# A change to a kernel

A Trainium2 kernel in Tile. Each change is traced through the code before it is run; then its result is given, and at the end why.

## The inputs

From the reference program:

~~~python
D_MODEL = 1024
BATCH = 1
SEQ = 1024
DEPTH = 1
SB_HEADS = 8
SB_HEAD_DIM = 128
SB_WIDTH = SB_HEADS * SB_HEAD_DIM
SB_BLOCK = 128
GDN_HEADS = 8
GDN_HEAD_DIM = 128
GDN_WIDTH = GDN_HEADS * GDN_HEAD_DIM
GDN_CONV = 4
GDN_CHUNK = 64
PEER_HEADS = 8
PEER_N_KEYS = 128
PEER_N_EXPERTS = PEER_N_KEYS * PEER_N_KEYS
PEER_D_KEY = 256
PEER_HALF = PEER_D_KEY // 2
PEER_TOPK = 16
PEER_TOKEN_BLOCK = 128
IN_WIDTH = 3 * SB_WIDTH + 3 * GDN_WIDTH + GDN_WIDTH + 2 * GDN_HEADS + 2 * D_MODEL
EPS = 1e-6
kernel_name = "hybrid_stickbreak_gdn_peer_block"
_drawn_inputs = setup_inputs
def setup_inputs(seed: int = 0) -> dict:
    key = jax.random.key(seed)
    ks = jax.random.split(key, 20)
    f32 = jnp.float32
    nrm = lambda k, shape, scale: jax.random.normal(k, shape, f32) * scale
    gain = lambda k, shape: 1.0 + 0.02 * jax.random.normal(k, shape, f32)
    dt = jnp.exp(jax.random.uniform(ks[7], (DEPTH, GDN_HEADS), f32, np.log(1e-3), np.log(1e-1)))
    return {
        "x": jax.random.normal(ks[0], (BATCH, SEQ, D_MODEL), f32),
        "mix_norm_w": gain(ks[1], (DEPTH, D_MODEL)),
        "w_in": nrm(ks[2], (DEPTH, D_MODEL, IN_WIDTH), D_MODEL ** -0.5),
        "sb_q_norm_w": gain(ks[3], (DEPTH, SB_HEAD_DIM)),
        "sb_k_norm_w": gain(ks[4], (DEPTH, SB_HEAD_DIM)),
        "gdn_conv_w": nrm(ks[5], (DEPTH, GDN_CONV, 3 * GDN_WIDTH), GDN_CONV ** -0.5),
        "gdn_a_log": jnp.log(jax.random.uniform(ks[6], (DEPTH, GDN_HEADS), f32, 1.0, 16.0)),
        "gdn_dt_bias": dt + jnp.log(-jnp.expm1(-dt)),
        "gdn_out_norm_w": gain(ks[8], (DEPTH, GDN_HEAD_DIM)),
        "w_branch_sb": nrm(ks[9], (DEPTH, SB_WIDTH, D_MODEL), SB_WIDTH ** -0.5),
        "w_branch_gdn": nrm(ks[10], (DEPTH, GDN_WIDTH, D_MODEL), GDN_WIDTH ** -0.5),
        "w_out": nrm(ks[11], (DEPTH, D_MODEL, D_MODEL), D_MODEL ** -0.5),
        "ffn_norm_w": gain(ks[12], (DEPTH, D_MODEL)),
        "peer_w_q": nrm(ks[13], (DEPTH, D_MODEL, PEER_HEADS * PEER_D_KEY), D_MODEL ** -0.5),
        "peer_keys1": nrm(ks[14], (DEPTH, PEER_HEADS, PEER_N_KEYS, PEER_HALF), PEER_HALF ** -0.5),
        "peer_keys2": nrm(ks[15], (DEPTH, PEER_HEADS, PEER_N_KEYS, PEER_HALF), PEER_HALF ** -0.5),
        "peer_u": nrm(ks[16], (DEPTH, PEER_N_EXPERTS, D_MODEL), D_MODEL ** -0.5),
        "peer_v": nrm(ks[17], (DEPTH, PEER_N_EXPERTS, D_MODEL), PEER_TOPK ** -0.5),
    }
def setup_inputs(seed=0):
    import zlib
    import numpy as np
    out = dict(_drawn_inputs(seed))
    spreads = {}
    factors = {'mix_norm_w': 2.896,
     'sb_q_norm_w': 7.777,
     'sb_k_norm_w': 7.49,
     'gdn_out_norm_w': 4.96,
     'ffn_norm_w': 24.874}
    for name, (base, spread) in spreads.items():
        noise = np.random.default_rng([zlib.crc32(name.encode()), seed]).standard_normal(out[name].shape)
        drawn = base * np.exp(spread * noise) if base else spread * noise
        out[name] = __import__('jax').numpy.asarray(drawn.astype(out[name].dtype))
    for name, factor in factors.items():
        out[name] = (out[name] * factor).astype(out[name].dtype)
    return out
~~~

## The kernel

This version passes the check below. Parts that the changes do not touch are left out, as marked.

~~~python
from contextlib import ExitStack, contextmanager
import numpy as np
import concourse.bass as bass
import concourse.tile as tile
from concourse import mybir
F32 = mybir.dt.float32
F32R = mybir.dt.float32r
BF16 = mybir.dt.bfloat16
I32 = mybir.dt.int32
U32 = mybir.dt.uint32
AF = mybir.ActivationFunctionType
OP = mybir.AluOpType
# ... lines 13 to 15 left out
P = 128
D = 1024
S = 1024
H = 8
TH = 512
NTB = TH // P
GT = 32
# ... lines 23 to 28 stand in the diff
C_BA = 7168
C_GS, C_GG = 7184, 8208
# ... lines 31 to 36 stand in the diff
        yield
        self.tc.cur_priority -= n
    def acts(self, ins):
        self.tc.stamp_issue_order_token(ins.ins, f"acttab{self.tok}")
    def back_to_exp(self):
        self.acts(self.nc.scalar.preload_act_table_set("natural_log_exp_and_others"))
        self.tok += 1
    def split(self, hi, lo, src, scale=None):
# ... lines 45 to 51 stand in the diff
    def mm3(self, out, l, r, first, last):
        mm = self.nc.tensor.matmul
        mm(out, l[0], r[0], start=first, stop=False)
        mm(out, l[0], r[1], start=False, stop=False)
        mm(out, l[1], r[0], start=False, stop=last)
    def rsqrt(self, out, x, pool, n):
# ... lines 58 to 60 left out
        nc.scalar.activation(a, a, AF.Exp, scale=-0.5)
# ... lines 62 to 64 left out
        nc.vector.tensor_scalar(b, b, -0.5, 1.5, op0=OP.mult, op1=OP.add)
        nc.vector.tensor_tensor(out, a, b, op=OP.mult)
    def load_w(self, src, c0, n=CB):
        hi = self.wp.tile([P, KD, n], F32R, name="w_hi")
        lo = self.wp.tile([P, KD, n], F32R, name="w_lo")
        for k0 in range(0, KD, 4):
            raw = self.wraw.tile([P, 4, n], F32, name="w_raw")
            self.nc.sync.dma_start(raw, src[k0 * P:(k0 + 4) * P, c0:c0 + n].rearrange("(k p) n -> p k n", p=P))
            for k in range(k0, k0 + 4, 2):
                self.split(hi[:, k:k + 2], lo[:, k:k + 2], raw[:, k - k0:k - k0 + 2])
        return hi, lo
# ... lines 76 to 84 left out
    def consts(self, cp, cg, cm, tp):
        nc, i = self.nc, self.i
        jp = tp.tile([P, P], I32, name="jp")
        nc.gpsimd.iota(jp, pattern=[[1, P]], base=0, channel_multiplier=-1)
        self.ident = cp.tile([P, P], F32, name="ident")
        nc.vector.tensor_scalar(self.ident, jp, 0.0, None, op0=OP.is_equal)
        self.identr = cm.tile([P, P], F32R, name="identr")
        nc.vector.tensor_scalar(self.identr, jp, 0.0, None, op0=OP.is_equal)
        self.strict = cm.tile([P, P], BF16, name="strict")
# ... lines 94 to 101 stand in the diff
        nc.vector.tensor_scalar(self.ntri, jp, 0.0, -1.0, op0=OP.is_le, op1=OP.mult)
        self.nones = cm.tile([P, P], F32R, name="nones")
        nc.vector.tensor_scalar(self.nones, jp, 1000.0, -1.0, op0=OP.is_le, op1=OP.mult)
        self.ones = cm.tile([P, P], F32, name="ones")
# ... lines 106 to 115 left out
        self.lev = []
        for l in range(7):
            m = cm.tile([P, P], BF16, name=f"lev{l}")
            nc.vector.tensor_single_scalar(jj, pp, l, op=OP.logical_shift_right)
            nc.vector.tensor_scalar(m, jj, 1.0, -1.0, op0=OP.is_equal, op1=OP.mult)
            nc.vector.tensor_tensor(m, m, self.strict, op=OP.mult)
            self.lev.append(m)
        def col(name, src, n):
            t = cm.tile([P, n], F32, name=name)
            nc.sync.dma_start(t, src)
            return t
        self.qw = col("qw", i["sb_q_norm_w"].rearrange("o p -> p o"), 1)
        nc.vector.tensor_scalar(self.qw, self.qw, float(P) ** -0.5, None, op0=OP.mult)
        self.kw = col("kw", i["sb_k_norm_w"].rearrange("o p -> p o"), 1)
        self.gow = col("gow", i["gdn_out_norm_w"].rearrange("o p -> p o"), 1)
        self.convw = cm.tile([P, 4, 24], F32, name="convw")
        for t in range(4):
            nc.sync.dma_start(self.convw[:, t], i["gdn_conv_w"][0, t].rearrange("(k p) -> p k", p=P))
        self.dtb = cm.tile([P, H], F32, name="dtb")
# ... lines 135 to 143 left out
        rows = tp.tile([P, 4], F32, name="rows")
# ... lines 145 to 192 left out
                ps2 = self.pmm.tile([P, 2, 2, P], F32, name="mm")
# ... lines 194 to 210 left out
            ps = self.pmm.tile([P, NTB, P], F32, name="mm")
# ... lines 212 to 218 left out
                ps2 = self.pmm.tile([P, 2, CB], F32, name="mm")
# ... lines 220 to 222 left out
    def sb_attend(self, half, head, q, kts, vs):
        nc, pool, mm = self.nc, self.ch, self.nc.tensor.matmul
        nb = len(kts)
        po = self.pc.tile([P, TH], F32, name="pc")
        pc = self.pc.tile([P, TH], F32, name="pc")
        for j in reversed(range(nb)):
            rel = j - (nb - NTB)
# ... lines 230 to 232 left out
            first, last = j == nb - 1, j == 0
# ... lines 234 to 237 left out
            nc.scalar.activation(t[:, c0:], t[:, c0:], AF.Exp, scale=-1.0)
            nc.scalar.activation(t[:, c0:], t[:, c0:], AF.Ln, bias=1.0)
            nc.vector.scalar_tensor_tensor(t[:, c0:], pz[:, c0:], 0.0, t[:, c0:], op0=OP.max, op1=OP.add)
            if diag:
                nc.vector.tensor_tensor(t[:, c0:d1], t[:, c0:d1], self.strict, op=OP.mult)
            hi = pool.tile([P, TH], F32R, name="sb_hi", bufs=3)
            lo = pool.tile([P, TH], F32R, name="sb_lo", bufs=3)
            self.split(hi[:, c0:], lo[:, c0:], t[:, c0:])
            mm(pz[:, c0:], self.ntri, hi[:, c0:], start=False, stop=True, skip_group_check=True)
            mm(pz[:, c0:], self.ntri, lo[:, c0:], start=False, stop=True, skip_group_check=True)
            if diag:
                mm(pz[:, c0:d1], self.identr, self.negr_strict, start=False, stop=True, skip_group_check=True)
            a = pool.tile([P, TH], F32, name="sb_a", bufs=3)
            if diag:
                nc.scalar.activation(a[:, c0:d1], pz[:, c0:d1], AF.Exp)
            if d1 < TH:
                nc.scalar.copy(a[:, d1:], pc[:, d1:])
                nc.vector.tensor_tensor(a[:, d1:], pz[:, d1:], a[:, d1:], op=OP.add)
                nc.scalar.activation(a[:, d1:], a[:, d1:], AF.Exp)
            mm(po[:, c0:], vs[j], a[:, c0:], start=first, stop=True, skip_group_check=True)
# ... lines 258 to 263 stand in the diff
    def sb_proj(self, half, hx, pair):
        nc = self.nc
        B = self.qkv.tile([P, 8, TH], F32, name="qkv")
# ... lines 267 to 291 left out
    def mixers(self, half, hx):
        tp = lambda name, bufs: self.tc.tile_pool(name=name, bufs=bufs, reuse_waits="tile")
        with self.tc.tile_pool(name="pj", bufs=2, side="right", reuse_waits="tile") as self.pj, tp("qkv", 2) as self.qkv, \
                tp("gg", 1) as gg:
            nxt = self.sb_proj(half, hx, 0)
            with tp("sc", 2) as self.ch:
                for pair in range(H // 2):
                    cur = nxt
                    with self.later(2000):
                        if pair < H // 2 - 1:
                            nxt = self.sb_proj(half, hx, pair + 1)
                        else:
                            G = self.gdn_gates(half, hx, gg)
# ... lines 305 to 316 left out
    def gdn_gates(self, half, hx, pool):
# ... lines 318 to 320 left out
        ps = self.pmm.tile([P, TH], F32, name="mm")[0:16]
# ... lines 322 to 325 left out
        ps = self.pmm.tile([P, NTB, 16], F32, name="mm")
# ... lines 327 to 336 left out
        nc.scalar.activation(e, e, AF.Exp, scale=-1.0)
        nc.scalar.activation(e, e, AF.Ln, bias=1.0)
        nc.vector.scalar_tensor_tensor(a, a, 0.0, e, op0=OP.max, op1=OP.add)
        nc.vector.tensor_tensor(g, a, self.nega[:, None, :].to_broadcast([P, NTB, H]), op=OP.mult)
        ps2 = self.pmm.tile([P, 2, n], F32, name="mm")
        nc.tensor.matmul(ps2[:, 0], self.tri_incl, f(g), start=True, stop=True)
        nc.tensor.matmul(ps2[:, 1], self.ones, f(g), start=True, stop=True)
        G = {"beta": beta}
        G["gc"], G["ngc"], G["wk"], G["eg"], G["egl"] = t("gc"), t("ngc"), t("wk"), t("eg"), t("egl")
        nc.vector.tensor_copy(f(G["gc"]), ps2[:, 0])
        nc.vector.tensor_scalar(f(G["ngc"]), ps2[:, 0], -1.0, None, op0=OP.mult)
# ... lines 348 to 354 left out
    def gdn_proj(self, half, hx, pair):
        nc, pool = self.nc, self.pj
        B = self.qkv.tile([P, 8, TH], F32, name="qkv")
        for n, col in enumerate((C_GQ, C_GK, C_GV, C_GZ)):
            w = self.load_w(self.i["w_in"][0], col + pair * CB)
            for h in range(2):
                ps = self.pmm.tile([P, TH], F32, name="mm")
# ... lines 362 to 365 left out
                else:
                    blk = n * H + pair * 2 + h
                    x = pool.tile([P, 2 * TH], F32, name="pj")[:, 0:3 + TH]
                    nc.vector.tensor_copy(x[:, 0:3], self.halo[:, blk])
                    nc.scalar.copy(x[:, 3:], ps)
                    nc.vector.tensor_copy(self.halo[:, blk], x[:, TH:TH + 3])
                    cw = lambda t: self.convw[:, t, blk:blk + 1]
                    nc.scalar.activation(y, ps, AF.Copy, scale=cw(3))
                    for t in range(3):
                        nc.vector.scalar_tensor_tensor(y, x[:, t:t + TH], cw(t), y, op0=OP.mult, op1=OP.add)
        self.acts(nc.scalar.activation(B, B, AF.Silu))
        self.back_to_exp()
        return [{nm: B[:, 2 * n + h] for n, nm in enumerate("qkvz")} for h in range(2)]
    def gdn_head(self, half, head, G, r):
        nc, pool, mm = self.nc, self.ch, self.nc.tensor.matmul
# ... lines 381 to 383 left out
        col = lambda nm, c: G[nm][:, c, head:head + 1]
        W = lambda nm, **kw: pool.tile([P, NTB, P], F32, name=nm, **kw)
# ... lines 386 to 388 left out
        for a, src in enumerate((qT, kT)):
            sq = W("g_TN").rearrange("p a b -> p (a b)")
            nc.scalar.activation(sq, src, AF.Square)
            for c in range(NTB):
                mm(pn2[:, a * 4 + c:a * 4 + c + 1], tb_sl(sq, c), self.ones[:, 0:1], start=True, stop=True)
        T = lambda nm: pool.tile([P, NTB], F32, name=nm)
        nrm = pool.tile([P, 8], F32, name="g_nrm")
        nc.vector.tensor_scalar(nrm, pn2, EPS, None, op0=OP.add)
        tq, tk = nrm[:, 0:4], nrm[:, 4:8]
        rk, rho, r2, br2, brr = T("g_rk"), T("g_rho"), T("g_r2"), T("g_br2"), None
        self.rsqrt(rk, tk, pool, NTB)
        nc.vector.tensor_tensor(rho, rk, tk, op=OP.mult)
# ... lines 401 to 412 stand in the diff
        MT = W("g_MT")
        for c in range(NTB):
            nc.vector.scalar_tensor_tensor(MT[:, c], pk[:, c], br2[:, c:c + 1], dec[:, c], op0=OP.mult, op1=OP.mult)
        M = W("g_M")
        p3 = pg()
# ... lines 418 to 429 stand in the diff
            lev = odd(self.lev[l])
            p4 = pg()
            for c in range(NTB):
                nc.tensor.transpose(p4[:, c], TT[:, c], self.ident)
            nc.scalar.copy(TN, p4)
            p5 = pg()[:, 0:2].rearrange("p c d -> p (c d)").rearrange("p (c d) -> p c d", c=NTB)
            for c in range(NTB):
                mm(p5[:, c], M[:, c], odd(TT[:, c]), start=True, stop=True)
            n = lev.shape[1]
            r4 = lambda a: a.rearrange("p c (b s) -> p c b s", s=1 << l)
            nc.vector.tensor_tensor(r4(X), r4(p5), lev[:, None].to_broadcast([P, NTB, n, 1 << l]), op=OP.mult)
            p6 = pg()[:, 0:2].rearrange("p c d -> p (c d)").rearrange("p (c d) -> p c d", c=NTB)
            for c in range(NTB):
# ... lines 443 to 448 stand in the diff
        at = W("g_at", bufs=1)
        nc.vector.tensor_tensor(at, pq, dec, op=OP.mult)
        kn, vn = W("g_kn", bufs=1), W("g_vn", bufs=1)
        p1 = pg()
        for c in range(NTB):
            nc.tensor.transpose(p1[:, c], tb_sl(kT, c), self.ident)
        for c in range(NTB):
            nc.scalar.activation(kn[:, c], p1[:, c], AF.Copy, scale=col("wk", c))
        p2 = pg()
        for c in range(NTB):
            nc.tensor.transpose(p2[:, c], tb_sl(vT, c), self.ident)
        for c in range(NTB):
            nc.scalar.activation(vn[:, c], p2[:, c], AF.Copy, scale=rho[:, c:c + 1])
        St = self.state[:, head]
        o = dec
        for c in range(NTB):
# ... lines 465 to 468 left out
            nc.vector.scalar_tensor_tensor(R, ps[:, 0], col("neg_eg", c), vn[:, c], op0=OP.mult, op1=OP.add)
            o1 = pool.tile([P, P], F32, name="g_o1")
            nc.scalar.activation(o1, ps[:, 1], AF.Copy, scale=col("eg", c))
            ps = self.pc.tile([P, P], F32, name="pc")
            mm(ps, TT[:, c], R, start=True, stop=True)
            u = pool.tile([P, P], F32, name="g_u")
            nc.scalar.activation(u, ps, AF.Copy, scale=br2[:, c:c + 1])
            ps = self.pc.tile([P, 2, P], F32, name="pc")
            mm(ps[:, 0], kn[:, c], u, start=True, stop=True)
# ... lines 478 to 483 stand in the diff
            nc.scalar.activation(jk, o[:, c], AF.Square, accum_out=m[:, c:c + 1])
        t2, fr = T("g_t2"), T("g_fr")
# ... lines 486 to 492 stand in the diff
        ot = sz
        nc.vector.scalar_tensor_tensor(ot, f(p7), self.gow, sz, op0=OP.mult, op1=OP.mult)
        nc.sync.dma_start(self.o_gdn[half][head], ot)
    def gate_logits(self, half, hx):
        nc = self.nc
        for br, gcol in enumerate((C_GS, C_GG)):
            for c in range(D // CB):
                w = self.load_w(self.i["w_in"][0], gcol + c * CB)
                for j in range(2):
                    ps = self.pmm.tile([P, TH], F32, name="mm")
                    self.proj_T(ps, w, hx, j)
# ... lines 504 to 509 stand in the diff
        for br, (osrc, wname) in enumerate(((self.o_sb, "w_branch_sb"), (self.o_gdn, "w_branch_gdn"))):
            o = [pool.tile([P, KD, TH], F32R, name=f"o{a}") for a in range(2)]
            for h in range(H):
                raw = pool.tile([P, TH], F32, name="o_raw", bufs=3)
                nc.sync.dma_start(raw, osrc[half][h])
                self.split(o[0][:, h], o[1][:, h], raw)
            for c in range(D // CB):
                wb = self.load_w(self.i[wname][0], c * CB)
                for j in range(2):
# ... lines 519 to 522 left out
                    pb = self.pmm.tile([P, TH], F32, name="mm")
                    self.proj_T(pb, wb, o, j)
                    if br == 0:
                        nc.vector.tensor_tensor(part[:, k], pb, th, op=OP.mult)
                    else:
# ... lines 528 to 533 stand in the diff
        for tb in range(NTB):
            t0 = half * TH + tb * P
            nc.sync.dma_start(x2[:, tb], self.i["x"][0, t0:t0 + P, :])
        for c in range(D // CB):
            w = self.load_w(self.i["w_out"][0], c * CB)
            for tb in range(NTB):
                if tb % 2 == 0:
                    ps2 = self.pmm.tile([P, 2, CB], F32, name="mm")
# ... lines 542 to 547 stand in the diff
        for t, nm in enumerate(("peer_keys1", "peer_keys2")):
            raw = kp.tile([P, H, P], F32, name="kraw", bufs=2)
            nc.sync.dma_start(raw, self.i[nm][0].rearrange("h n d -> n h d"))
            for h0 in range(0, H, 4):
                ps = self.pzt([P, 4, P])
                for h in range(4):
                    nc.tensor.transpose(ps[:, h], raw[:, h0 + h], self.ident)
                nc.scalar.copy(kt[:, h0:h0 + 4, t], ps)
        nc.sync.dma_start(self.keys_d, kt)
    def ffn_norm(self, half, x2, hx, pool):
        nc = self.nc
        wrow = pool.tile([P, D], F32, name="ffnw")
        nc.sync.dma_start(wrow, self.i["ffn_norm_w"].to_broadcast([P, D]))
        for tb in range(NTB):
            h2 = self.norm_T(hx, x2[:, tb], wrow, tb, pool)
            nc.sync.dma_start(self.h2_d[half * NTB + tb], h2)
            nc.sync.dma_start(self.x2_d[half * NTB + tb], x2[:, tb])
# ... lines 565 to 567 left out
    def norm_T(self, hx, x, wrow, tb, pool):
# ... lines 569 to 572 left out
        nc.vector.tensor_scalar(ss, ss, 1.0 / D, EPS, op0=OP.mult, op1=OP.add)
# ... lines 574 to 576 left out
        for k0 in range(0, KD, 4):
            ps = self.pzt([P, 4, P])
            for k in range(4):
                nc.tensor.transpose(ps[:, k], h[:, (k0 + k) * P:(k0 + k + 1) * P], self.ident)
            self.split(*[a[:, k0:k0 + 4, tb * P:(tb + 1) * P] for a in hx], ps)
# ... lines 582 to 589 left out
    def route(self, half, hx, pool):
        nc, mm = self.nc, self.nc.tensor.matmul
        K = 16
        v = [self.rb.tile([P, 2, H, K], F32, name="r_v", bufs=4) for _ in range(NTB)]
        ix = [self.rb.tile([P, 2, H, K], U32, name="r_ix", bufs=4) for _ in range(NTB)]
        for h in range(H):
            w = self.load_w(self.i["peer_w_q"][0], h * CB)
            q = []
            for t in range(2):
                ps = self.pmm.tile([P, TH], F32, name="mm")
                self.proj_T(ps, w, hx, t)
                qt = pool.tile([P, TH], F32, name="r_q", bufs=3)
                nc.scalar.copy(qt, ps)
                q.append(qt)
            for tb in range(0, NTB, 2):
# ... lines 605 to 608 left out
                           start=True, stop=True)
                s = pool.tile([P, 2, 2, P], F32, name="r_s", bufs=2)
                nc.scalar.copy(s, ps)
# ... lines 612 to 617 stand in the diff
        K = 16
        blk = half * NTB + tb
        B3 = [P, H, K]
        pool = self.rb
        cand = pool.tile([P, H, P], F32, name="r_scr")[:, :, 0:112]
        nc.vector.tensor_tensor(cand[:, :, 0:64].rearrange("p h (i j) -> p h i j", j=16),
                                v[:, 0, :, 0:4, None].to_broadcast([P, H, 4, 16]),
                                v[:, 1, :, None, :].to_broadcast([P, H, 4, 16]), op=OP.add)
        nc.vector.tensor_tensor(cand[:, :, 64:112].rearrange("p h (i j) -> p h i j", j=4),
                                v[:, 0, :, 4:16, None].to_broadcast([P, H, 12, 4]),
                                v[:, 1, :, None, 0:4].to_broadcast([P, H, 12, 4]), op=OP.add)
        cv = pool.tile(B3, F32, name="r_cv")
        c = pool.tile(B3, U32, name="r_c")
        for h in range(H):
            self.top16(cv[:, h], c[:, h], cand[:, h])
        g = self.gate[blk].rearrange("p (h k) -> p h k", k=K)
        nc.vector.tensor_tensor(g, cv, cv[:, :, 0:1].to_broadcast(B3), op=OP.subtract)
        nc.scalar.activation(g, g, AF.Exp)
        gs = pool.tile([P, H], F32, name="r_gs")
        nc.vector.tensor_reduce(gs, g, axis=AX.X, op=OP.add)
# ... lines 638 to 655 stand in the diff
                                       op0=OP.mult, op1=OP.add)
        HH = H // 2
        B4 = [P, HH, K, K]
        e = []
        for t in range(2):
            et = T(f"r_f{'ab'[t]}")
            for h0 in (0, HH):
                hs = slice(h0, h0 + HH)
                oh = pool.tile([P, D], F32, name="r_scr").rearrange("p (h k j) -> p h k j", h=HH, k=K)
                nc.vector.tensor_tensor(oh, tab[:, t, hs, None, :].to_broadcast(B4),
                                        fi[t][:, hs, :, None].to_broadcast(B4), op=OP.subtract)
                nc.vector.tensor_reduce(et[:, hs], oh, axis=AX.X, op=OP.min, apply_absolute_value=True)
            e.append(et)
        if blk in self.ef:
            for t in range(2):
                nc.vector.tensor_scalar(self.ef[blk][t].rearrange("p (h k) -> p h k", k=K), e[t], 256.0, None, op0=OP.mult)
            return
        x = self.expert[blk].rearrange("p (h k) -> p h k", k=K)
        nc.vector.scalar_tensor_tensor(e[0], e[0], float(P), e[1], op0=OP.mult, op1=OP.add)
        nc.vector.tensor_scalar(x, e[0], 256.0, None, op0=OP.mult)
    def gate_consts(self, pool):
        nc = self.nc
        self.R = pool.tile([P, GT, P], F32R, name="gt_R")
        nc.vector.tensor_tensor(self.R, self.sel[:, :, None].to_broadcast([P, GT, P]),
                                self.selv[:, None, :].to_broadcast([P, GT, P]), op=OP.mult)
        self.L = [pool.tile([P, P], F32R, name=f"gt_L{a}") for a in range(2)]
        for L in self.L:
            nc.vector.tensor_scalar(L, self.iota128, 0.0, 1.0, op0=OP.mult, op1=OP.add)
    def gate_table(self, n, blk, pool):
        nc, mm = self.nc, self.nc.tensor.matmul
        ps = self.pzt([P, 2, P])
        for a, src in enumerate((self.ef[blk][0], self.gate[blk])):
# ... lines 688 to 692 left out
        nc.vector.tensor_scalar(er[:, 0], self.ef[blk][1], -64.0, None, op0=OP.add)
        nc.vector.tensor_tensor(er[:, 1], er[:, 0].bitcast(F32), er[:, 0].bitcast(F32), op=OP.mult)
        R = 8
        for c in range(P // GT):
            L = self.L[c % 2]
            for a in range(2):
                nc.sync.dma_start(L[a * GT:(a + 1) * GT].bitcast(F32), er[c * GT:(c + 1) * GT, a].bitcast(F32))
            stg = pool.tile([P, P, GT], F32, name="gt_stg", bufs=2)
            for t0 in range(0, GT, R):
                t1 = c * GT + t0
                B = [P, R, P]
                o1 = pool.tile(B, F32, name="gt_o1", bufs=3)
                nc.vector.tensor_tensor(o1, self.iota128[:, None, :].to_broadcast(B),
                                        tr[:, 0, t1:t1 + R, None].to_broadcast(B), op=OP.is_equal)
                o2 = pool.tile(B, F32, name="gt_o2", bufs=3)
                gated = t1 // R % 2 == 0
                for u0 in range(0, R, 4):
                    pd = self.pz.tile([P, 4, P], F32, name="pz1")
                    mm(pd, L[0:3 * GT], self.R[0:3 * GT, t0 + u0:t0 + u0 + 4], start=True, stop=True)
                    if gated:
                        for u in range(4):
                            t = t1 + u0 + u
                            nc.scalar.activation(o2[:, u0 + u], pd[:, u], AF.Relu, scale=tr[:, 2, t:t + 1],
                                                 bias=tr[:, 1, t:t + 1])
                    else:
                        nc.scalar.activation(o2[:, u0:u0 + 4], pd, AF.Relu, scale=-1.0, bias=1.0)
                if not gated:
                    nc.vector.tensor_tensor(o1, o1, tr[:, 1, t1:t1 + R, None].to_broadcast(B), op=OP.mult)
                for u0 in range(0, R, 4):
                    pg = self.pc.tile([P, 4, P], F32, name="pc")
# ... lines 723 to 728 stand in the diff
        nb = len(blks)
        W = nb * P
# ... lines 731 to 737 stand in the diff
            up = pool(name="up", bufs=2)
            def prep(e1):
                raw = up.tile([P, D], F32, name="u_raw")
                nc.sync.dma_start(raw, U[e1 * P:(e1 + 1) * P, :])
                ut = [up.tile([P, KD, P], F32R, name=f"ut{a}") for a in range(2)]
                for k0 in range(0, KD, 4):
                    ps = self.pz.tile([P, 4, P], F32, name="pz0")
                    for k in range(4):
                        nc.tensor.transpose(ps[:, k], raw[:, (k0 + k) * P:(k0 + k + 1) * P], self.ident)
                    self.split(ut[0][:, k0:k0 + 4], ut[1][:, k0:k0 + 4], ps)
                return ut
            uts, acts, A, gts, Vs = [prep(0)], [], [], [], []
            def scores():
                e1 = len(acts)
                if e1 + 1 < NE1:
                    uts.append(prep(e1 + 1))
                ut = uts[e1]
                ps = self.pmm.tile([P, W], F32, name="mm")
# ... lines 756 to 760 left out
                act = up.tile([P, W], F32, name="u_act", bufs=NA)
                nc.scalar.activation(act, ps, AF.Gelu)
                acts.append(act)
            def weigh(vp):
                e1 = len(A)
# ... lines 766 to 772 stand in the diff
                self.split(a2[0], a2[1], act)
                A.append(a2)
            def values(vp):
                k = len(Vs)
# ... lines 777 to 786 stand in the diff
            with self.tc.tile_pool(name="gt", bufs=1, reuse_waits="tile") as gt:
                self.gate_consts(gt)
                for n, blk in enumerate(blks):
                    if blk >= NTB:
                        routes[blk - NTB]()
                    self.gate_table(n, blk, gt)
                    for e1 in range(PRE * n // nb, PRE * (n + 1) // nb):
                        scores()
            with self.later(20000):
                for blk in range(NTB, S // P):
                    if blk not in blks:
                        routes[blk - NTB]()
            gctx.close()
# ... lines 800 to 813 stand in the diff
                    ps = [self.pc.tile([P, 512], F32, name="pc") if n % 2 else self.pz.tile([P, 512], F32, name="pz1")
                          for n in range(nb)]
                for n in range(nb):
                    self.mm3(ps[n], [a[:, n * P:(n + 1) * P] for a in A[g * G + q]], Vs[k], q == 0, q == G - 1)
# ... lines 818 to 833 stand in the diff
        nc = self.nc
        n = H * 16
        self.row_bufs = [(self.gp, f"gb_row{k}") for k in range(4)]
        turn = 0
        for blk in blks:
            h2 = self.gp.tile([P, D], F32, name="gb_h2", bufs=1)
            nc.sync.dma_start(h2, self.h2_d[blk])
            act = self.gp.tile([P, n], F32, name="gb_act")
            ix = self.expert[blk]
            acc = None
            for p in range(2 * n):
                if p == n:
                    self.acts(nc.scalar.activation(act, act, AF.Gelu))
                    self.back_to_exp()
                    nc.vector.tensor_tensor(act, act, self.gate[blk], op=OP.mult)
                    acc = self.gp.tile([P, D], F32, name="gb_h2", bufs=1)
                    nc.sync.dma_start(acc, self.x2_d[blk])
                pool, name = self.row_bufs[turn % len(self.row_bufs)]
# ... lines 852 to 855 left out
                                             in_offset=bass.IndirectOffsetOnAxis(ap=ix[:, q:q + 1], axis=0))
                if p < n:
                    i = nc.vector.scalar_tensor_tensor(r, r, 1.0, h2, op0=OP.mult, op1=OP.mult, accum_out=act[:, q:q + 1])
# ... lines 859 to 873 stand in the diff
        if x2_in is None:
            self.mixers(half, hx)
            with tp("mo") as mo:
                mg = new_h()
                self.merge(half, mg, mo)
        hb = st.enter_context(tp("hb"))
        with tp("rt") as rt:
            with tp("fn") as fn:
# ... lines 882 to 884 left out
                if x2_in is None:
# ... lines 886 to 890 left out
            with tp("rq") as rq:
                routes = self.route(half, hf, rq)
                if half == 0 and x2_in is None:
# ... lines 894 to 897 left out
def block_kernel(tc, ins, out, x2_in=None, dense_blks=(2, 3, 6, 7), G=8):
    b = Block(tc, ins, out)
    b.dense_blks = list(dense_blks)
    nc = tc.nc
    with ExitStack() as ctx:
# ... lines 903 to 909 left out
        b.gl_d = [[[dr.tile([P, TH], F32, name=f"gl{a}{c}_{h}") for h in range(KD)] for c in range(2)] for a in range(2)]
        b.hd_d = {n: [dr.tile([P, KD, P], F32, name=f"hd{n}_{a}") for a in range(2)] for n in b.dense_blks if n < NTB}
        b.g_d = dr.tile([len(b.dense_blks) * P // GT, P, P, GT], F32, name="g_d")
        b.h2_d = [dr.tile([P, D], F32, name=f"h2d{a}") for a in range(S // P)]
        b.x2_d = [dr.tile([P, D], F32, name=f"x2d{a}") for a in range(S // P)]
# ... lines 915 to 923 left out
        with ExitStack() as rctx:
            right = lambda name, bufs: rctx.enter_context(tc.tile_pool(name=name, bufs=bufs, side="right"))
            cm = right("cm", 1)
# ... lines 927 to 930 left out
            with tc.tile_pool(name="ctmp", bufs=1) as tp:
                b.consts(cp, cg, cm, tp)
                hx = new_h()
                if x2_in is None:
                    b.norm_in(0, hx, tp)
                b.keys_T(tp)
            with ExitStack() as st:
                hf, hx, routes = b.half(0, hx, new_h, st, x2_in)
                with b.later(1000):
                    routes[0]()
                with b.later(6000):
# ... lines 942 to 952 stand in the diff
def kernel(**inputs):
    import concourse.bacc as bacc
    from concourse.bass_utils import run_bass_kernel_spmd
    nc = bacc.Bacc("TRN2", target_bir_lowering=False, num_devices=1)
    arrays, ins = {}, {}
    for name in _INS:
        a = np.ascontiguousarray(inputs[name])
        arrays[name] = a
        ins[name] = nc.dram_tensor(name, a.shape, mybir.dt.from_np(a.dtype), kind="ExternalInput").ap()
    out = nc.dram_tensor("out", (1, S, D), F32, kind="ExternalOutput").ap()
    with tile.TileContext(nc) as tc:
        block_kernel(tc, ins, out)
    return run_bass_kernel_spmd(nc, [arrays], core_ids=[0]).results[0]["out"]
~~~

## The check

Each version is built for the chip and then run in the instruction-level simulator with its race detector on. The run must end, and the outputs must be finite and agree with the reference within bounds. A version can fail by a data race, a semaphore race, a deadlock, NaN or inf, wrong values, a read of memory that it has not written, or a refusal by the build. The simulator fills memory that was never written with NaN and refuses most reads of bytes that still belong to an earlier tile. Tile gives a tile its slot at its first write; tiles of one tag take their slots in the order in which the code first writes them, while other ready work may be reordered; a deadlock over slots is found when the kernel is built.

## Change 1, to the kernel above

~~~diff
--- before.py
+++ after.py
@@ -23,6 +23,7 @@
 KD = D // P
 CB = 256
 EPS = 1e-6
+PACE = dict(sb=1.1, gdn=1.8, logits=2.5, merge=4.0, out=1.5, route=1.0, table=0, dense=5.0)
 NEG = -1e30
 C_Q, C_K, C_V = 0, 1024, 2048
 C_GQ, C_GK, C_GV, C_GZ = 3072, 4096, 5120, 6144
@@ -31,6 +32,7 @@
 class Block:
     def __init__(self, tc, ins, out):
         self.tc, self.nc, self.i, self.out, self.tok, self.turn = tc, tc.nc, ins, out, 0, 0
+        self.rows, self.due = None, 0.0
     @contextmanager
     def later(self, n):
         self.tc.cur_priority += n
@@ -45,7 +47,7 @@
         nc = self.nc
         if scale is None:
             nc.scalar.copy(hi, src)
-            self.last = nc.vector.tensor_tensor(lo, src, hi.bitcast(F32), op=OP.subtract)
+            nc.vector.tensor_tensor(lo, src, hi.bitcast(F32), op=OP.subtract)
         else:
             nc.scalar.activation(hi, src, AF.Copy, scale=scale)
             nc.vector.scalar_tensor_tensor(lo, src, scale, hi.bitcast(F32), op0=OP.mult, op1=OP.subtract)
@@ -94,8 +96,9 @@
         nc.vector.tensor_scalar(self.strict, jp, 0.0, None, op0=OP.is_gt)
         self.tri_incl = cm.tile([P, P], F32, name="tri_incl")
         nc.vector.tensor_scalar(self.tri_incl, jp, 0.0, None, op0=OP.is_ge)
-        self.neg_excl = cm.tile([P, P], BF16, name="neg_excl")
-        nc.vector.tensor_scalar(self.neg_excl, jp, 0.0, NEG, op0=OP.is_lt, op1=OP.mult)
+        self.negr_excl = cm.tile([P, NTB, P], F32R, name="negr_excl")
+        for c in range(NTB):
+            nc.vector.tensor_scalar(self.negr_excl[:, c], jp, 0.0, NEG, op0=OP.is_lt, op1=OP.mult)
         self.negr_strict = cm.tile([P, P], F32R, name="negr_strict")
         nc.vector.tensor_scalar(self.negr_strict, jp, 0.0, NEG, op0=OP.is_le, op1=OP.mult)
         self.ntri = cm.tile([P, P], F32R, name="ntri")
@@ -258,6 +261,7 @@
             if not last:
                 mm(pc[:, c0:], self.nones, hi[:, c0:], start=first, stop=True, skip_group_check=True)
                 mm(pc[:, c0:], self.nones, lo[:, c0:], start=False, stop=True, skip_group_check=True)
+            self.gather("sb")
         o = pool.tile([P, TH], F32, name="sb_a", bufs=3)
         nc.scalar.copy(o, po)
         nc.sync.dma_start(self.o_sb[half][head], o)
@@ -401,12 +405,13 @@
         nc.vector.reciprocal(r2, tk)
         nc.vector.tensor_tensor(br2, r2, G["beta"][:, :, head], op=OP.mult)
         px = pg()
-        for c in range(NTB):
-            mm(px[:, c], col("gc", c).to_broadcast([P, P]), self.ident, start=True, stop=True)
+        mm(f(px), self.identr, f(self.negr_excl), start=True, stop=True)
+        for c in range(NTB):
+            mm(px[:, c], col("gc", c).to_broadcast([P, P]), self.ident, start=False, stop=True,
+               skip_group_check=True)
         dec = W("g_dec")
-        nc.vector.tensor_tensor(dec, px, self.neg_excl[:, None, :].to_broadcast([P, NTB, P]), op=OP.add)
-        for c in range(NTB):
-            nc.scalar.activation(dec[:, c], dec[:, c], AF.Exp, bias=col("ngc", c))
+        for c in range(NTB):
+            nc.scalar.activation(dec[:, c], px[:, c], AF.Exp, bias=col("ngc", c))
         pk = pg()
         for c in range(NTB):
             mm(pk[:, c], tb_sl(kT, c), tb_sl(kT, c), start=True, stop=True)
@@ -418,12 +423,14 @@
         for c in range(NTB):
             nc.tensor.transpose(p3[:, c], MT[:, c], self.ident)
         nc.scalar.copy(M, p3)
-        lev = lambda l: self.lev[l][:, None, :].to_broadcast([P, NTB, P])
-        X, TT = MT, W("g_TT")
-        nc.vector.tensor_tensor(X, MT, lev(0), op=OP.mult)
-        nc.vector.tensor_tensor(TT, X, self.ident[:, None, :].to_broadcast([P, NTB, P]), op=OP.add)
-        TN = W("g_TN")
-        X = X[:, 0:2].rearrange("p c d -> p (c d)").rearrange("p (c d) -> p c d", c=NTB)
+        TT, TN = W("g_TT"), W("g_TN")
+        nc.scalar.copy(TT, self.ident[:, None, :].to_broadcast([P, NTB, P]))
+        odd = lambda a: a.rearrange("p (b o s) -> p b o s", o=2, s=1)[:, :, 1, 0]
+        o3 = lambda a: a.rearrange("p c (b o) -> p c b o", o=2)[:, :, :, 1]
+        to = o3(TT)
+        nc.vector.tensor_tensor(to, o3(MT), odd(self.lev[0])[:, None].to_broadcast([P, NTB, P // 2]), op=OP.mult)
+        nc.vector.tensor_tensor(to, to, odd(self.ident)[:, None].to_broadcast([P, NTB, P // 2]), op=OP.add)
+        X = MT[:, 0:2].rearrange("p c d -> p (c d)").rearrange("p (c d) -> p c d", c=NTB)
         for l in range(1, 7):
             odd = lambda a: a.rearrange("p (b o s) -> p b o s", o=2, s=1 << l)[:, :, 1]
             cmp = lambda a: a.rearrange("p c d -> p (c d)").rearrange("p (b s) -> p b s", s=1 << l)
@@ -443,6 +450,7 @@
                 mm(p6[:, c], TN[:, c], X[:, c], start=True, stop=True)
             to = odd(f(TT))
             nc.vector.tensor_tensor(to, cmp(p6), to, op=OP.add)
+            self.gather("gdn")
         pq = pg()
         for c in range(NTB):
             mm(pq[:, c], tb_sl(kT, c), tb_sl(qT, c), start=True, stop=True)
@@ -478,6 +486,7 @@
             mm(ps[:, 1], at[:, c], u, start=True, stop=True)
             nc.vector.scalar_tensor_tensor(St, St, col("egl", c), ps[:, 0], op0=OP.mult, op1=OP.add)
             nc.vector.tensor_tensor(o[:, c], ps[:, 1], o1, op=OP.add)
+            self.gather("gdn")
         m = T("g_m")
         jk = pool.tile([P, P], F32, name="g_o1")
         for c in range(NTB):
@@ -486,7 +495,8 @@
         nc.vector.tensor_scalar(t2, tq, EPS * P, None, op0=OP.mult)
         nc.vector.scalar_tensor_tensor(t2, m, 1.0 / P, t2, op0=OP.mult, op1=OP.add)
         self.rsqrt(fr, t2, pool, NTB)
-        nc.vector.tensor_tensor(o, o, fr[:, :, None].to_broadcast([P, NTB, P]), op=OP.mult)
+        for c in range(NTB):
+            nc.scalar.activation(o[:, c], o[:, c], AF.Copy, scale=fr[:, c:c + 1])
         p7 = pg()
         for c in range(NTB):
             nc.tensor.transpose(p7[:, c], o[:, c], self.ident)
@@ -504,6 +514,7 @@
                     y = self.pj.tile([P, 2 * TH], F32, name="pj")[:, 0:TH]
                     nc.scalar.copy(y, ps)
                     nc.sync.dma_start(self.gl_d[half][br][c * 2 + j], y)
+                    self.gather("logits")
     def merge(self, half, mg, pool):
         nc = self.nc
         part = pool.tile([P, KD, TH], F32, name="part")
@@ -528,6 +539,7 @@
                         nc.vector.tensor_tensor(th, pb, th, op=OP.mult)
                         nc.vector.tensor_tensor(th, th, part[:, k], op=OP.add)
                         self.split(mg[0][:, k], mg[1][:, k], th)
+                    self.gather("merge")
             self.back_to_exp()
     def out_proj(self, half, mg, x2):
         nc = self.nc
@@ -542,6 +554,7 @@
                 self.proj_N(ps2[:, tb % 2], w, mg, tb)
                 xa = x2[:, tb, c * CB:(c + 1) * CB]
                 nc.vector.tensor_tensor(xa, ps2[:, tb % 2], xa, op=OP.add)
+                self.gather("out")
     def keys_T(self, kp):
         nc = self.nc
         kt = kp.tile([P, H, 2, P], F32, name="kt")
@@ -612,6 +625,7 @@
                 for u in range(2):
                     for t in range(2):
                         self.top16(v[tb + u][:, t, h], ix[tb + u][:, t, h], s[:, u, t])
+                self.gather("route")
         return [lambda tb=tb: self.route_block(half, tb, v[tb], ix[tb]) for tb in range(NTB)]
     def route_block(self, half, tb, v, ix):
         nc = self.nc
@@ -638,18 +652,14 @@
         nc.vector.reciprocal(gs, gs)
         nc.vector.tensor_tensor(g, g, gs[:, :, None].to_broadcast(B3), op=OP.mult)
         T = lambda nm, dt=F32: pool.tile(B3, dt, name=nm)
-        a, b = T("r_a", U32), T("r_b", U32)
-        fa, fb, big, fi = T("r_fa"), T("r_fb"), T("r_big"), [T("r_i"), T("r_j")]
-        nc.vector.tensor_scalar(big, c, 64.0, None, op0=OP.is_ge)
-        for t, (o1, s1, o2, s2, off) in enumerate(((OP.logical_shift_right, 4, OP.logical_shift_right, 2, -12.0),
-                                                   (OP.bitwise_and, 15, OP.bitwise_and, 3, 0.0))):
-            nc.vector.tensor_single_scalar(a, c, s1, op=o1)
-            nc.vector.tensor_single_scalar(b, c, s2, op=o2)
-            nc.vector.tensor_copy(fa, a)
-            nc.vector.tensor_copy(fb, b)
-            nc.vector.scalar_tensor_tensor(fb, fb, off, fa, op0=OP.add, op1=OP.subtract)
-            nc.vector.tensor_tensor(fb, fb, big, op=OP.mult)
-            nc.vector.tensor_tensor(fi[t], fa, fb, op=OP.add)
+        a, b, fi = T("r_a", U32), T("r_b", U32), [T("r_i"), T("r_j")]
+        nc.vector.tensor_single_scalar(a, c, 4, op=OP.logical_shift_right)
+        nc.vector.tensor_single_scalar(b, c, 2, op=OP.logical_shift_right)
+        nc.vector.scalar_tensor_tensor(fi[0], b, -12.0, a, op0=OP.add, op1=OP.max)
+        nc.vector.tensor_single_scalar(a, c, 15, op=OP.bitwise_and)
+        nc.vector.tensor_single_scalar(b, c, 12, op=OP.bitwise_and)
+        nc.vector.scalar_tensor_tensor(fi[1], c, 64.0, b, op0=OP.is_ge, op1=OP.mult)
+        nc.vector.tensor_tensor(fi[1], a, fi[1], op=OP.subtract)
         tab = pool.tile([P, 2, H, K], F32, name="r_tab")
         nc.vector.scalar_tensor_tensor(tab.rearrange("p t h k -> p (t h) k"), ix.rearrange("p t h k -> p (t h) k"),
                                        1.0 / 256, self.iota16[:, None, :].to_broadcast([P, 2 * H, K]),
@@ -723,6 +733,7 @@
                     for u in range(u0, u0 + 4):
                         mm(pg[:, u - u0], o2[:, u], o1[:, u], start=True, stop=True)
                     nc.scalar.copy(stg[:, :, t0 + u0:t0 + u0 + 4], pg.rearrange("p t e -> p e t"))
+                self.gather("table")
             nc.sync.dma_start(self.g_d[(n * P + c * GT) // GT], stg)
     def dense(self, hx, blks, G, routes, gctx):
         nc, mm = self.nc, self.nc.tensor.matmul
@@ -731,7 +742,7 @@
         x0 = TH - W
         NE1 = P
         GQ = 4
-        LEAD, SL, PRE, NA, AB, VB, GB = 6, 0, 6, 6, 10, 6, 1
+        LEAD, SL, PRE, NA, AB, VB, GB = 6, 0, 8, 8, 10, 6, 1
         U, V = self.i["peer_u"][0], self.i["peer_v"][0]
         with ExitStack() as ctx:
             pool = lambda *a, **k: ctx.enter_context(self.tc.tile_pool(*a, reuse_waits="tile", **k))
@@ -766,7 +777,10 @@
                 act = acts[e1]
                 if e1 % GQ == 0:
                     gts.append(vp.tile([P, W // GT, GQ, GT], F32, name="d_g", bufs=GB))
-                    nc.sync.dma_start(gts[-1], self.g_d[:, :, e1:e1 + GQ, :].rearrange("c p q t -> p c q t"))
+                    nc_ = W // GT // (1 if e1 else nb)
+                    for c in range(0, W // GT, nc_):
+                        nc.sync.dma_start(gts[-1][:, c:c + nc_],
+                                          self.g_d[c:c + nc_, :, e1:e1 + GQ, :].rearrange("c p q t -> p c q t"))
                 a3 = act.rearrange("p (c t) -> p c t", t=GT)
                 nc.vector.tensor_tensor(a3, a3, gts[-1][:, :, e1 % GQ], op=OP.mult)
                 a2 = [vp.tile([P, W], F32R, name=f"d_a{a}", bufs=AB) for a in range(2)]
@@ -777,10 +791,9 @@
                 e1, dh = k // (2 * G) * G + k % G, k // G % 2
                 raw = up.tile([P, 2, 512], F32, name="v_raw")
                 nc.sync.dma_start(raw, V[e1 * P:(e1 + 2) * P, dh * 512:dh * 512 + 512].rearrange("(q p) d -> p q d", p=P))
-                for q in range(2):
-                    v2 = [vp.tile([P, 512], F32R, name=f"d_v{a}", bufs=VB) for a in range(2)]
-                    self.split(v2[0], v2[1], raw[:, q])
-                    Vs.append(v2)
+                v2 = [vp.tile([P, 2, 512], F32R, name=f"d_v{a}", bufs=VB // 2) for a in range(2)]
+                self.split(v2[0], v2[1], raw)
+                Vs.extend([[a[:, q] for a in v2] for q in range(2)])
             for n, blk in enumerate(b for b in blks if b < NTB):
                 for a in range(2):
                     nc.sync.dma_start(hx[a][:, :, x0 + n * P:x0 + (n + 1) * P].bitcast(F32), self.hd_d[blk][a])
@@ -800,14 +813,11 @@
             vp = pool(name="vp", bufs=2)
             acc = vp.tile([P, nb, D], F32, name="d_acc", bufs=1)
             gp2 = pool(name="gp2", bufs=1)
-            self.row_bufs += [(gp2, f"gb_row{4 + k}") for k in range(0)]
-            for n, blk in enumerate(blks):
-                nc.sync.dma_start(acc[:, n], self.x2_d[blk])
+            self.row_bufs += [(gp2, f"gb_row{4 + k}") for k in range(2)]
             for k in range(0, VB, 2):
                 values(vp)
             for k in range(LEAD):
                 weigh(vp)
-            paced = 0
             for k in range(2 * NE1):
                 g, dh, q = k // (2 * G), k // G % 2, k % G
                 if q == 0:
@@ -818,16 +828,18 @@
                     if q == G - 1:
                         sl = slice(dh * 512, dh * 512 + 512)
                         nc.vector.tensor_tensor(acc[:, n, sl], ps[n], acc[:, n, sl], op=OP.add)
+                if k == 1:
+                    for n, blk in enumerate(blks):
+                        nc.sync.dma_start(acc[:, n], self.x2_d[blk])
                 if k % 2 == 1:
                     if len(acts) < min(NE1, k // 2 + 1 + LEAD + SL):
                         scores()
                     if len(A) < NE1:
                         weigh(vp)
-                    n = int(4.8 * (k // 2 + 1)) - paced
-                    self.gather(n, self.last)
-                    paced += n
+                    self.gather("dense")
                     if len(Vs) < 2 * NE1:
                         values(vp)
+            del self.row_bufs[4:]
             for n, blk in enumerate(blks):
                 nc.sync.dma_start(self.out[0, blk * P:(blk + 1) * P, :], acc[:, n])
     def gather_rows(self, blks):
@@ -859,15 +871,26 @@
                 else:
                     i = nc.vector.scalar_tensor_tensor(acc, r, act[:, q:q + 1], acc, op0=OP.mult, op1=OP.add)
                 if self.anchor is not None:
-                    self.tc.add_manual_dep(i.ins, self.anchor.ins.name, mybir.DependencyInfo(
+                    self.tc.add_manual_dep(i.ins, self.anchor.name, mybir.DependencyInfo(
                         mybir.DependencyClass.NoSync, mybir.DependencyReason.DATA), reason="pace")
                 if p == 2 * n - 1:
                     nc.sync.dma_start(self.out[0, blk * P:(blk + 1) * P, :], acc)
                 yield
-    def gather(self, n, anchor=None):
-        self.anchor = anchor
-        for _ in range(n):
-            next(self.rows, None)
+    def gather(self, phase=None):
+        if self.rows is None:
+            return
+        if phase is None:
+            self.anchor = None
+            for _ in self.rows:
+                pass
+            return
+        self.due += PACE[phase]
+        ins = self.nc.cur_bb.bb.instructions
+        self.anchor = next(i for i in reversed(ins) if i.engine == mybir.EngineType.DVE)
+        with self.later(1000000):
+            while self.due >= 1:
+                self.due -= 1
+                next(self.rows, None)
     def half(self, half, hx, new_h, st, x2_in):
         nc, tc = self.nc, self.tc
         tp = lambda name, **k: tc.tile_pool(name=name, bufs=1, reuse_waits="tile", **k)
@@ -942,11 +965,9 @@
                     for f in routes[1:]:
                         f()
             b.rows = b.gather_rows([n for n in range(S // P) if n not in b.dense_blks])
-            with b.later(1000000):
-                b.gather(400)
             hf, hx, routes = b.half(1, hx, new_h, ctx, x2_in)
         b.dense(hf, b.dense_blks, G, routes, gctx)
-        b.gather(S * H * 16)
+        b.gather()
 _INS = ("x", "mix_norm_w", "w_in", "sb_q_norm_w", "sb_k_norm_w", "gdn_conv_w", "gdn_a_log", "gdn_dt_bias",
         "gdn_out_norm_w", "w_branch_sb", "w_branch_gdn", "w_out", "ffn_norm_w", "peer_w_q", "peer_keys1",
         "peer_keys2", "peer_u", "peer_v")
~~~

### Trace

1. Inventory in diff order.
- `PACE`, `self.rows`, `self.due`: new pacing state; `self.last` goes.
- `neg_excl` [P,P] BF16 becomes `negr_excl` [P,NTB,P] F32R.
- `self.gather(...)` calls in sb, gdn (two), logits, merge, out, route, table, dense.
- `px`: the mask enters by matmul in one PSUM bank; `dec` is written by Exp straight from PSUM.
- `TT`: identity copy, then odd columns only. `o` is scaled on ScalarE.
- `route_block`: shorter index arithmetic; `r_fa`, `r_fb`, `r_big` go.
- `PRE`, `NA` 6 to 8; `d_g` load split; `d_v` becomes [P,2,512] with 3 slots; two rows in `gp2`; `acc` load moved to k==1; `del self.row_bufs[4:]`.
- `gather` rewritten; the anchor comes from the instruction list; `b.gather(400)` goes.

2. Mask. `mm(f(px), self.identr, f(self.negr_excl), start=True` gives sum over k of ident[k,m]*negr[k,n] = negr[m,n]. The width is 4*128 = 512 fp32, exactly one bank. Four matmuls with `start=False` follow, each on 128 columns. Does any overwrite instead of add? The first matmul set the bits on all 512 columns, and the Trainium skill's PSUM page says a matmul without the first flag adds where the bit is set and that PSUM writes land in issue order. So px = mask + gc. Products with zero are 0 * -1e30 = 0, no NaN. Exp of about -1e30 is 0, as the old sum gave. Operand types: F32R with F32R, then F32 with F32. `negr_excl` is fully written by the loop c = 0..3 in `consts`. The definition of `f` is in left-out lines; later printed code uses `f(TT)` and `f(p7)` on the same shape.

3. TT. `lev[0]` is -1 only where `jj` is 1 and the strict mask holds (col > row). Building `pp` is left out; the name and the level scheme suggest the xor of the indices, which puts the nonzeros at rows 2b, columns 2b+1. Even columns of the old TT were then identity only, and `nc.scalar.copy(TT, ident...)` supplies them. Odd columns: `o3(TT)` is [P,4,64], `odd(self.lev[0])` is [P,64], broadcast to [P,4,64]; to = MT*lev, then plus ident odd columns. This equals the old value. MT is not changed before X is written at l = 1, and M was already copied out of p3. `odd` with s=1 gives `[:, :, 1, 0]`, rank 2; it is redefined in the loop before `lev = odd(self.lev[l])`. TT is wholly written before the transposes.

4. Output scaling. `activation(o[:, c], o[:, c], AF.Copy, scale=fr[:, c:c + 1])` has a [P,1] fp32 scale and in-place equal addresses; the value is the same product.

5. Index arithmetic. First output: max((c>>2)-12, c>>4). c=0: max(-12,0)=0. c=63: max(3,3)=3. c=56: max(2,3)=3. c=64: max(4,4)=4. c=111: max(15,6)=15. This agrees with the old selection everywhere, since (c>>2)-12 never exceeds c>>4 below 64 and never falls below it from 64. Second: (c&15) - (c>=64)*(c&12); c=63 gives 15, c=111 gives 15-12=3=c&3. U32 inputs into F32 outputs: the vector page says integers are converted and exact below 2^24. Mixed `a` (U32) and `fi[1]` (F32) has its like in the printed `ix` with `iota16`. Rewriting `a` after reading it is a same-tile hazard that Tile orders.

6. Gather progress. Could block 4 be processed before `expert[4]` is written in code order? Blocks 0,1,4,5 take 256 steps each, so block 4 starts at step 512. Half 1 calls: sb 8 heads * 8 j = 64 * 1.1 = 70.4; gdn 8*(6+4)=80 * 1.8 = 144; logits 16*2.5 = 40; merge 16*4 = 64; out 16*1.5 = 24; route 16*1 = 16. The sum is 358.4, assuming each is called once in half 1 (the call lines are partly left out). Table adds 0, and the remainder stays below 1. Block 4 therefore begins inside the dense loop, after `routes[blk - NTB]()` for blocks 4 and 5 was issued. Dense adds 128*5 = 640, total 998 of 1024; `b.gather()` takes the remaining 26. During half 0 `self.rows is None` returns.

7. `self.row_bufs`. It is set when the generator first runs. The first sb gather makes due 1.1, so it exists before `self.row_bufs += ...`. After dense, `del self.row_bufs[4:]` precedes the closing of `gp2`, so the last 26 steps use `gp` only. `turn % len` going from 6 to 4 just picks another tag.

8. Anchor. The anchor is the newest DVE instruction in program order, and each paced gather `scalar_tensor_tensor` gets a NoSync edge behind it on the same engine. Can a cycle form? The anchor is older in code than the gather op; it could wait on a gather only through a gather tile's tag, and those (`gb_row`, `gb_h2`, `gb_act`) are first written in code order. If the anchor is an earlier gather op, the edge is merely repeated. `.name` replaces `.ins.name` because the list holds raw instructions; that Tile keeps its trace in `cur_bb` at this point is not printed.

9. Table switches. The gather's Gelu at step 128 falls in the mixers and that of block 1 at step 384 in dense. The activation page says a load is put before every activation that needs one, and each gather pair takes its own token number. The token's full effect is not shown; printed uses bind an activation with its preload.

10. Dense loop. PRE gives `PRE*n//nb` = 0,2,4,6,8, so 8 acts in 8 slots. LEAD weighs 0..5. k=1: 8 < 7 is false, weigh(6). k=3: 8 < 8 is false, weigh(7). k=5: 8 < 9, `scores()` writes act 8 into the slot of act 0, already read. At k=243 the limit is 128, so act 127 and its weighing follow in step. No weigh lacks its act. AB is unchanged: at k=16g+8, 8g+10 were weighed, which is ten live.

11. `d_v`: three tiles hold six slices. At k=1 both slices of tile 0 have been read at k=0 and 1 before `values` writes the fourth. A middle trip is the same: k=101 has consumed tile 50 before tile 53. `Vs.extend` yields lists of hi and lo, as `mm3` indexes. `raw[:, q]` order is kept.

12. `d_g`: e1=0 gives nc_ = 16//1//4 if nb=4, since `1 if e1 else nb` is nb; chunks 0,4,8,12 cover 16. For e1=4, nc_=16. All bytes are written before the multiply. `acc` is loaded at k==1 and first read at q==7, k=7, and all four n are loaded.

13. Space. Growth is 4 KiB for `u_act`, 8 KiB for `gp2`, 1.75 KiB for `negr_excl`, less the dropped route tiles. Visible dense tiles: vp 16+8+40+24 = 88, up 48 with two slots, gp2 8, hx 32, making 176 KiB. The `gp` rows, gates and outer pools are set up in left-out lines, so the total cannot be formed. No overflow is shown.

14. Weighing. Nothing printed fails. The riskiest new access is the gather crossing into block 4; it is closed by the count 358 < 512 before dense and the routes issued ahead of the loop. Remaining risks are the unseen space total and slot waits under the new pacing. The forecast is a pass.

Verdict before the run: it passes the check (chance of passing: 77 in 100).

### Result

The version passed the check.

## Why change 1 passed

A near version produced NaN or inf:

~~~text
NonfiniteError: dt.float32@pz0_3658_set:[[512, 128], [1, 128]]_acted has 5460 nonfinite elements, 33.3251953125%
~~~

From that version to this one:

~~~diff
--- before.py
+++ after.py
@@ -406,7 +406,8 @@
         nc.vector.tensor_tensor(br2, r2, G["beta"][:, :, head], op=OP.mult)
         px = pg()
-        for c in range(NTB):
-            mm(px[:, c], col("gc", c).to_broadcast([P, P]), self.ident, start=True, stop=True)
-        mm(f(px), self.identr, f(self.negr_excl), start=False, stop=True, skip_group_check=True)
+        mm(f(px), self.identr, f(self.negr_excl), start=True, stop=True)
+        for c in range(NTB):
+            mm(px[:, c], col("gc", c).to_broadcast([P, P]), self.ident, start=False, stop=True,
+               skip_group_check=True)
         dec = W("g_dec")
         for c in range(NTB):
~~~

The place that could most easily break is the shared PSUM bank `px`. The PSUM page decides it: `first_mm` clears the written-bits of the whole 2 KiB bank, and a matmul without it adds where a bit is set and overwrites where it is clear. Here one matmul, `mm(f(px), self.identr, f(self.negr_excl), start=True, stop=True)`, covers all 512 columns and sets every bit, so the four `start=False` matmuls add `gc` onto the mask.

In the near version four `start=True` matmuls came first. Each cleared the bits of the one before, so only block 3 kept its bits, and the mask matmul overwrote blocks 0 to 2. Those held 0 or -1e30 without `gc`, and `nc.scalar.activation(dec[:, c], px[:, c], AF.Exp, bias=col("ngc", c))` became exp(-gc) on unmasked elements, which overflows once the decay has summed far enough.

The message fits: an activated 128-column slice of a `pz0` tile with 5460 nonfinite elements. Unmasked means column >= row, so if the last 104 rows overflow, the count is 104*105/2 = 5460. That the slice is `px` is likely, since `pg` is not printed. The result on a chip was not run; the page measures the same bit behaviour on trn2.

The trace in hindsight. The forecast was right. Step 2 decided it: it asked whether a later matmul overwrites, and closed that with the first matmul's 512 columns and the written-bits rule.

The recounts hold: 358.4 before dense, 998.4 after it, 26 remaining, and 176 KiB visible.

Step 14 named the gather's crossing into block 4 as riskiest; the near run shows the bank order of step 2 was at least as exposed.

Steps 2, 3, 6, 8, 9 and 13 rested partly on left-out lines (`f`, `pp`, the call sites, the instruction list, the token, the outer pools). The pass settles the space total, the slot waits and the anchor for this build and simulator.

To carry over. When a mask or bias is moved into matmul accumulation, check that an earlier matmul has written every column to be added to, with no `start=True` in that PSUM bank and those quadrants in between; several narrow starts followed by a wide accumulate lose all but the last block.
